# A change to a kernel

A Trainium2 kernel in Tile. Each change is traced through the code before it is run; then its result is given, and at the end why.

## The inputs

From the reference program:

~~~python
D_MODEL = 2048
BATCH = 1
SEQ = 512
DEPTH = 1
CHUNK = 64
N_BRANCH = 3
EPS = 1e-6
HG_DK = 128
HG_DV = 128
HG_WIDTH = D_MODEL // 2
HG_HEADS = HG_WIDTH // HG_DK
HG_VWIDTH = HG_HEADS * HG_DV
S5_WIDTH = D_MODEL // 2
S5_GROUP = 16
S5_GROUPS = S5_WIDTH // S5_GROUP
S5_STATE = 64
FOX_DH = 128
FOX_WIDTH = D_MODEL // 2
FOX_HEADS = FOX_WIDTH // FOX_DH
Q_BLOCK = 128
IN_SIZES = (HG_WIDTH, HG_WIDTH, HG_VWIDTH, HG_VWIDTH,
            S5_WIDTH, S5_WIDTH,
            FOX_WIDTH, FOX_WIDTH, FOX_WIDTH, FOX_HEADS, FOX_WIDTH,
            N_BRANCH * D_MODEL)
IN_WIDTH = sum(IN_SIZES)
kernel_name = 'hybrid_hgrn2_s5_fox_gated_merge'
_drawn_inputs = setup_inputs
def setup_inputs(seed: int = 0) -> dict:
    key = jax.random.key(seed)
    ks = jax.random.split(key, 24)
    f32 = jnp.float32
    nrm = lambda k, shape, s: jax.random.normal(k, shape, f32) * s
    n_idx = jnp.arange(S5_STATE, dtype=f32)
    return {
        'x': nrm(ks[0], (BATCH, SEQ, D_MODEL), 1.0),
        'norm_g': 1.0 + nrm(ks[1], (DEPTH, D_MODEL), 0.02),
        'w_in': nrm(ks[2], (DEPTH, D_MODEL, IN_WIDTH), D_MODEL ** -0.5),
        'b_gate': nrm(ks[3], (DEPTH, N_BRANCH * D_MODEL), 0.02),
        'fox_bf': jax.random.uniform(ks[4], (DEPTH, FOX_HEADS), f32, 1.0, 4.0),
        'hg_lb': nrm(ks[5], (DEPTH, HG_WIDTH), 0.1),
        'hg_norm_g': 1.0 + nrm(ks[6], (DEPTH, HG_VWIDTH), 0.02),
        's5_a_re': -0.5 + nrm(ks[7], (DEPTH, S5_GROUPS, S5_STATE), 0.01),
        's5_a_im': math.pi * n_idx + nrm(ks[8], (DEPTH, S5_GROUPS, S5_STATE), 0.01),
        's5_log_dt': jax.random.uniform(ks[9], (DEPTH, S5_GROUPS), f32, math.log(1e-3), math.log(1e-1)),
        's5_b_re': nrm(ks[10], (DEPTH, S5_GROUPS, S5_STATE, S5_GROUP), (2 * S5_GROUP) ** -0.5),
        's5_b_im': nrm(ks[11], (DEPTH, S5_GROUPS, S5_STATE, S5_GROUP), (2 * S5_GROUP) ** -0.5),
        's5_c_re': nrm(ks[12], (DEPTH, S5_GROUPS, S5_GROUP, S5_STATE), (2 * S5_STATE) ** -0.5),
        's5_c_im': nrm(ks[13], (DEPTH, S5_GROUPS, S5_GROUP, S5_STATE), (2 * S5_STATE) ** -0.5),
        's5_d': nrm(ks[14], (DEPTH, S5_WIDTH), 1.0),
        's5_w_glu': nrm(ks[15], (DEPTH, S5_WIDTH, 2 * S5_WIDTH), S5_WIDTH ** -0.5),
        'w_br_a': nrm(ks[16], (DEPTH, HG_VWIDTH, D_MODEL), HG_VWIDTH ** -0.5),
        'w_br_b': nrm(ks[17], (DEPTH, S5_WIDTH, D_MODEL), S5_WIDTH ** -0.5),
        'w_br_c': nrm(ks[18], (DEPTH, FOX_WIDTH, D_MODEL), FOX_WIDTH ** -0.5),
        'w_out': nrm(ks[19], (DEPTH, D_MODEL, D_MODEL), D_MODEL ** -0.5),
        'final_g': 1.0 + nrm(ks[20], (D_MODEL,), 0.02),
    }
def setup_inputs(seed=0):
    import zlib
    import numpy as np
    out = dict(_drawn_inputs(seed))
    spreads = {}
    factors = {'norm_g': 3.586,
     'b_gate': 8.0,
     'hg_norm_g': 24.294,
     's5_a_re': 64.0,
     's5_a_im': 64.0,
     's5_log_dt': 64.0,
     's5_b_re': 64.0,
     's5_b_im': 64.0,
     's5_c_re': 64.0,
     's5_c_im': 64.0,
     'final_g': 8.252}
    for name, (base, spread) in spreads.items():
        noise = np.random.default_rng([zlib.crc32(name.encode()), seed]).standard_normal(out[name].shape)
        drawn = base * np.exp(spread * noise) if base else spread * noise
        out[name] = __import__('jax').numpy.asarray(drawn.astype(out[name].dtype))
    for name, factor in factors.items():
        out[name] = (out[name] * factor).astype(out[name].dtype)
    return out
~~~

## The kernel

This version passes the check below. Parts that the changes do not touch are left out, as marked.

~~~python
import math
from contextlib import ExitStack
import concourse.bass as bass
import concourse.tile as tile
from concourse import mybir
from concourse._compat import with_exitstack
F32 = mybir.dt.float32
F32R = mybir.dt.float32r
BF16 = mybir.dt.bfloat16
I32 = mybir.dt.int32
U8 = mybir.dt.uint8
AF = mybir.ActivationFunctionType
ALU = mybir.AluOpType
MULT, ADD, SUB, MAX, MIN = ALU.mult, ALU.add, ALU.subtract, ALU.max, ALU.min
P = 128
T = 512
NT = T // P
D = 2048
KD = D // P
W = 1024
KW = W // P
H = 8
EPS = 1e-6
CHUNK = 64
NCH = T // CHUNK
K2, T2 = KD // 2, T // 2
LEVELS = (1, 2, 4, 8, 16, 32, 64)
NPAIR = 32
QP = 4
NQ = NPAIR // QP
L = 4
NC = T // L
AHEAD = 200
NEG = -1.0e30
MAGIC = 12582912.0
# ... lines 36 to 41 left out
PI_CLAMP = 3.1415925
GELU_S = math.sqrt(2.0 / math.pi)
@with_exitstack
def hybrid_kernel(ctx: ExitStack, tc: tile.TileContext, a: dict, out: bass.AP, dbg=None):
    nc = tc.nc
    V, S, G, TE = nc.vector, nc.scalar, nc.gpsimd, nc.tensor
    tt, ts, stt = V.tensor_tensor, V.tensor_scalar, V.scalar_tensor_tensor
    const = ctx.enter_context(tc.tile_pool(name="const", bufs=1))
    wp = ctx.enter_context(tc.tile_pool(name="wp", bufs=2))
    ps = ctx.enter_context(tc.tile_pool(name="ps", bufs=4, space=bass.MemoryType.PSUM))
    sm = ctx.enter_context(tc.tile_pool(name="sm", bufs=4, space=bass.MemoryType.PSUM))
    def acc(name):
        return ps.tile([P, 512], F32, tag="acc", name=name)
    def small(name):
        return sm.tile([P, 512], F32, tag="small", name=name)
    def load_const(key, shape, dt=F32, pool=const):
        t = pool.tile(shape, dt, name=key + "_t")
        nc.gpsimd.dma_start(t, a[key])
        return t
    early = {}
    def split(src, hi, lo):
        S.copy(hi, src)
        tt(lo, src, hi.bitcast(F32), SUB)
    def stream(key, g, k0, nk, n, dst=None):
        if (key, g, k0) in early:
            return early.pop((key, g, k0))
        with tc.high_priority(offset=AHEAD):
            raw = wp.tile([P, nk, n], F32, tag="wraw", name="wraw", bufs=3)
            nc.sync.dma_start(raw, a[key][g][:, k0 * n:(k0 + nk) * n].rearrange("p (k n) -> p k n", k=nk))
            if dst is None:
                hi = wp.tile([P, nk, n], F32R, tag="whi", name="whi", bufs=2)
                lo = wp.tile([P, nk, n], F32R, tag="wlo", name="wlo", bufs=2)
# ... lines 74 to 76 left out
        return hi, lo
    def mm3(o, wh, wl, mh, ml, first, last, swap=False):
        if swap:
            wh, wl, mh, ml = mh, ml, wh, wl
        for i, (l_, r_) in enumerate(((wh, mh), (wh, ml), (wl, mh))):
            TE.matmul(o, l_, r_, start=first and i == 0, stop=last and i == 2)
    def proj_cm(key, g, nk_all, mh, ml, mk=acc, n=256, order=None):
        step = 1024 // n
        outs = [mk(f"{key}{g}_{c}") for c in range(n // P)]
        order = order or range(0, nk_all, step)
        for k0 in order:
            hi, lo = stream(key, g, k0, step, n)
            for c, o in enumerate(outs):
                cs = slice(c * P, (c + 1) * P)
                for k in range(step):
                    mm3(o, hi[:, k, cs], lo[:, k, cs], mh(k0 + k), ml(k0 + k),
                        k0 == order[0] and k == 0, k0 == order[-1] and k == step - 1)
        return outs
    def proj_tm(key, g, nk_all, sh, sl, n, mk=acc, step=4):
        outs = [mk(f"{key}{g}_{t}") for t in range(NT)]
        for k0 in range(0, nk_all, step):
            hi, lo = stream(key, g, k0, step, n)
            for t, o in enumerate(outs):
                for k in range(step):
                    mm3(o[:, :n], hi[:, k, :], lo[:, k, :], sh(k0 + k, t), sl(k0 + k, t),
                        k0 + k == 0, k0 + k == nk_all - 1, swap=True)
        return outs
    def rsqrt(pool, o, x, n):
        r = pool.tile([P, n], F32, tag="rsq_r", name="rsq_r")
        t = pool.tile([P, n], F32, tag="rsq_t", name="rsq_t")
        S.activation(r, x, AF.Ln)
        S.activation(r, r, AF.Exp, scale=-0.5)
        tt(t, r, r, MULT)
        tt(t, t, x, MULT)
        ts(t, t, -0.5, 1.5, MULT, ADD)
        tt(o, r, t, MULT)
    def cmul(o_r, o_i, a_r, a_i, b_r, b_i, t1, t2):
        tt(t1, a_r, b_r, MULT)
        tt(t2, a_i, b_i, MULT)
        tt(o_r, t1, t2, SUB)
        tt(t1, a_r, b_i, MULT)
        tt(t2, a_i, b_r, MULT)
        tt(o_i, t1, t2, ADD)
    def use_ln_exp():
        tc.keep_in_program_order(S.preload_act_table_set("natural_log_exp_and_others"))
    ident = const.tile([P, P], F32, name="ident")
    nc.scalar.dma_start(ident, a["c_ident"])
    ones = const.tile([P, P], F32, name="ones")
    V.memset(ones, 1.0)
    use_ln_exp()
    L_, R_ = "left", "right"
    def pool(name, side):
        cm = tc.tile_pool(name=name, bufs=1, side=side)
        return cm.__enter__(), lambda: cm.__exit__(None, None, None)
    par = const.tile([P, 3, NPAIR], F32, name="par")
    nc.scalar.dma_start(par, a["s5_par"])
    dcol = const.tile([32, NPAIR], F32, name="dcol")
    nc.scalar.dma_start(dcol, a["s5_dskip"])
    bg = const.tile([P, 3, KD], F32, name="bg")
    nc.scalar.dma_start(bg, a["b_gate"])
    hp = ctx.enter_context(tc.tile_pool(name="hp", bufs=1))
    dp = ctx.enter_context(tc.tile_pool(name="dp", bufs=1, space=bass.MemoryType.DRAM))
    hT_hi = hp.tile([P, KD, T], F32R, tag="h0", name="hT_hi")
    hT_lo = hp.tile([P, KD, T], F32R, tag="h1", name="hT_lo")
    tf, end_tf = pool("tf", R_)
    T_hi = [tf.tile([P, K2, T2], F32R, name=f"T_hi{i}") for i in range(4)]
    T_lo = [tf.tile([P, K2, T2], F32R, name=f"T_lo{i}") for i in range(4)]
    xp, end_xp = pool("xp", R_)
    ng = const.tile([P, KD], F32, name="ng")
    xs = [xp.tile([P, D], F32, name=f"x{t}") for t in range(NT)]
    with tc.high_priority():
        for t in range(NT):
            nc.sync.dma_start(xs[t], a["x"][t * P:(t + 1) * P, :])
    nc.scalar.dma_start(ng, a["norm_g"])
    for t in range(NT):
        sq = T_lo[3].rearrange("p k t -> p (k t)")
        ss = xp.tile([P, 1], F32, name="ss", bufs=2)
        rs = xp.tile([P, 1], F32, name="rs", bufs=2)
        S.activation(sq, xs[t], AF.Square, accum_out=ss)
        ts(ss, ss, 1.0 / D, EPS, MULT, ADD)
        rsqrt(xp, rs, ss, 1)
        ts(xs[t], xs[t], rs, None, MULT)
    for k in (0, K2):
        raw = wp.tile([P, 4, 256], F32, tag="wraw", name="wraw", bufs=3)
        tc.keep_in_program_order(nc.sync.dma_start(
            raw, a["w_sg"][0][:, k * 256:(k + 4) * 256].rearrange("p (k n) -> p k n", k=4)))
        hi = wp.tile([P, 4, 256], F32R, tag="whi", name="whi", bufs=2)
        lo = wp.tile([P, 4, 256], F32R, tag="wlo", name="wlo", bufs=2)
        split(raw, hi, lo)
        early["w_sg", 0, k] = hi, lo
    for k0 in range(K2):
        hf = []
        for k in (k0, k0 + K2):
            pt = small("pt")
            for t in range(NT):
                TE.transpose(pt[:, t * P:(t + 1) * P], xs[t][:, k * P:(k + 1) * P], ident)
            hi = S.activation(hT_hi[:, k], pt, AF.Copy, scale=ng[:, k:k + 1])
            lo = stt(hT_lo[:, k], pt, ng[:, k:k + 1], hT_hi[:, k].bitcast(F32), MULT, SUB)
            if k == 0:
                tc.keep_in_program_order(hi)
                tc.keep_in_program_order(lo)
            f = xp.tile([P, T], F32, tag="hf", name="hf", bufs=2)
            S.activation(f, pt, AF.Copy, scale=ng[:, k:k + 1])
            hf.append(f)
        b11, b12, b21, b22 = (f[:, i * T2:(i + 1) * T2] for f in hf for i in range(2))
        t1, t2, t3, t4 = ts_ = [xp.tile([P, T2], F32, name=f"t{i}") for i in range(4)]
        for o, x, y in ((t1, b12, b11), (t3, b22, b12), (t2, b22, t1), (t4, t2, b21)):
            G.tensor_tensor(o, x, y, SUB)
        for i, t_ in enumerate(ts_):
            S.copy(T_hi[i][:, k0], t_)
            tt(T_lo[i][:, k0], t_, T_hi[i][:, k0].bitcast(F32), SUB)
    end_xp()
    ts(bg, bg, 0.5, None, MULT)
    def hh(k):
        return hT_hi[:, k, :]
    def hl(k):
        return hT_lo[:, k, :]
    def hth(k, t):
        return hT_hi[:, k, t * P:(t + 1) * P]
    def htl(k, t):
        return hT_lo[:, k, t * P:(t + 1) * P]
    kept = {}
    sw, end_sw = pool("sw", R_)
    def keep(key, g, t_):
        d = kept[key, g] = dp.tile([P, 2, T], F32, name=f"keep_{key}{g}")
        nc.scalar.dma_start(d.rearrange("p i t -> p (i t)"), t_)
    def fetch(pl, key, g, i=None, tag="kept", bufs=2):
        with tc.high_priority(offset=AHEAD):
            t_ = pl.tile([P, 2, T] if i is None else [P, T], F32, tag=tag, name=tag, bufs=bufs)
            nc.gpsimd.dma_start(t_, kept[key, g] if i is None else kept[key, g][:, i])
        return t_
    def silu2(key, g, z, o=None):
        o = o or sw.tile([P, 2, T], F32, tag="z", name="z", bufs=2)
        for c in range(2):
            th = sw.tile([P, T], F32, name="th")
            S.activation(th, z[c], AF.Tanh, scale=0.5)
            stt(o[:, c], th, 1.0, z[c], ADD, MULT)
        keep(key, g, o.rearrange("p c t -> p (c t)"))
    def gate(n, g, z):
        for c in range(2):
            d = 2 * g + c
            S.activation(z[:, c], z[:, c], AF.Tanh, scale=0.5, bias=bg[:, "abc".index(n), d:d + 1])
        keep("mg" + n, g, z.rearrange("p c t -> p (c t)"))
    count = {"form": 0, "prod": 0}
    def strassen(key, g, n=256, slots=False):
        def bh(j, l):
            ks, tl_ = slice(j * K2, (j + 1) * K2), slice(l * T2, (l + 1) * T2)
            return hT_hi[:, ks, tl_], hT_lo[:, ks, tl_]
        a_ = {}
        gt = G.tensor_tensor
        def raw(i, j):
            if j not in a_:
                a_[j] = t_ = sw.tile([P, K2 * 256], F32, name="raw", bufs=3)
                if n == 256:
                    nc.sync.dma_start(t_, a[key][g][:, j * K2 * 256:(j + 1) * K2 * 256])
                    t_ = t_.rearrange("p (k i n) -> p i k n", i=2, n=P)
                else:
                    t_ = t_.rearrange("p (i k n) -> p i k n", i=2, n=P)
                    for b in range(2):
                        nc.sync.dma_start(t_[:, b], a[key][2 * g + b][:, j * K2 * P:(j + 1) * K2 * P]
                                          .rearrange("p (k n) -> p k n", n=P))
                a_[j] = t_
            return a_[j][:, i]
        def sum_(n, x, y, op, o=None):
            a_[n] = wp.tile([P, K2, P], F32, tag="wraw", name=n, bufs=3) if o is None else o
            gt(a_[n], x, y, op)
        def form(n):
            if n == "s2":
                sum_("s1", raw(1, 0), raw(1, 1), ADD)
                sum_("s2", a_["s1"], raw(0, 0), SUB)
            elif n == "s3":
                sum_("s3", raw(0, 0), raw(1, 0), SUB)
            elif n == "s4":
                sum_("s4", raw(0, 1), a_["s2"], SUB, a_["s2"])
            src = raw(*n) if isinstance(n, tuple) else a_[n]
            pl = sw if count["form"] % 3 == 2 else wp
            count["form"] += 1
            nb = 1 if pl is sw else 2
            hi = pl.tile([P, K2, P], F32R, tag="whi", name="whi", bufs=nb)
            lo = pl.tile([P, K2, P], F32R, tag="wlo", name="wlo", bufs=nb)
            split(src, hi, lo)
            return hi, lo
        def prod(n, b):
            with tc.high_priority(offset=AHEAD):
                hi, lo = form(n)
            count["prod"] += 1
            o = (acc if count["prod"] % 2 else small)("r")[:, :T2]
            for k in range(K2):
                mm3(o, hi[:, k], lo[:, k], b[0][:, k], b[1][:, k], k == 0, k == K2 - 1)
            return o
        def tf_(i):
            return T_hi[i], T_lo[i]
        def half(nm):
            return sw.tile([P, T2], F32, tag=nm, name=nm)
        p1, u2, u3 = half("p1"), half("u2"), half("u3")
        o = sw.tile([P, 2, T], F32, tag="z", name="z", bufs=2)
        def end(i, l, x, y, op):
            if slots:
                d = o[:, i].rearrange("p (t c) -> p c t", t=L)[:, l * (NC // 2):(l + 1) * (NC // 2)]
                x, y = (v.rearrange("p (c t) -> p c t", t=L) for v in (x, y))
            else:
                d = o[:, i, l * T2:(l + 1) * T2]
            tt(d, x, y, op)
        S.copy(p1, prod((0, 0), bh(0, 0)))
        tt(u2, p1, prod("s2", tf_(1)), ADD)
        end(0, 0, p1, prod((0, 1), bh(1, 0)), ADD)
# ... lines 283 to 286 left out
        end(1, 1, u3, r, ADD)
        end(1, 0, u3, prod((1, 1), tf_(3)), SUB)
        end(0, 1, u4, prod("s4", bh(1, 1)), ADD)
        return o
    for g in range(KW // 2):
        if g < 3:
            silu2("sg", g, proj_cm("w_sg", g, KD, hh, hl, order=(0, 8, 4, 12)))
        else:
            z = strassen("w_sg", g)
            silu2("sg", g, [z[:, 0], z[:, 1]], z)
    for n in "cba":
        for g in range(KD // 2):
            gate(n, g, strassen("w_mg" + n, g))
    for key in ("hf", "hq", "hg", "fg", "su"):
        for g in range(KW // 2):
            z = strassen("w_" + key, g, 256 if key == "su" else P, slots=key == "su")
            if key in ("hg", "fg"):
                silu2(key, g, [z[:, 0], z[:, 1]], z)
            else:
                keep(key, g, z.rearrange("p c t -> p (c t)"))
    end_sw()
    end_tf()
    def s5_gen(sp, y_s):
        N = NPAIR
        def tl(nm, shape=None, **kw):
            return sp.tile(shape or [P, N], F32, name=nm, **kw)
        Z = [tl(f"Z{i}", [P, QP, L, 2, 16]) for i in range(2)]
        CA = [tl(f"CA{i}", [P, QP, L + 1, 2, 16]) for i in range(2)]
        TZ = tl("TZ", [P, QP, L, 32])
        EX = [tl(f"EX{i}", [P, QP, NC + 1]) for i in range(2)]
        for z in Z + CA + [TZ] + EX:
            G.memset(z, 0.0)
        ar, ai, ld = par[:, 0, :], par[:, 1, :], par[:, 2, :]
        n_, r_, p_, t_ = tl("n_"), tl("r_"), tl("p_"), tl("t_")
        k_ = sp.tile([P, N], I32, name="k_")
        def exp_exact(o, x):
            ts(r_, x, -300.0, 300.0, MAX, MIN)
            ts(n_, r_, LOG2E, MAGIC, MULT, ADD)
            ts(n_, n_, MAGIC, None, SUB)
            stt(r_, n_, -LN2_HI, r_, MULT, ADD)
            stt(r_, n_, -LN2_LO, r_, MULT, ADD)
            ts(p_, r_, 1.0 / 5040, None, MULT)
            for c in (720, 120, 24, 6, 2, 1):
                stt(p_, p_, 1.0 / c, r_, ADD, MULT)
            ts(p_, p_, 1.0, None, ADD)
            for i in range(2):
                ts(t_, n_, -126.0, 127.0, MAX, MIN)
                tt(n_, n_, t_, SUB)
                ts(k_, t_, 127.0, 8388608.0, ADD, MULT)
                tt(o if i else p_, p_, k_.bitcast(F32), MULT)
        dt_, mag, ang = tl("dt_"), tl("mag"), tl("ang")
        exp_exact(dt_, ld)
# ... lines 339 to 356 left out
        t1, t2 = tl("t1"), tl("t2")
# ... lines 358 to 377 left out
        NU = 7
        u_r, u_i = tl("u_r", [P, NU, N]), tl("u_i", [P, NU, N])
        w_r, w_i, v_r, v_i = tl("w_r"), tl("w_i"), tl("v_r"), tl("v_i")
        def unit(o_r, o_i, x_r, x_i):
            tt(t1, x_r, x_r, MULT)
            tt(t2, x_i, x_i, MULT)
            tt(t1, t1, t2, ADD)
            ts(t1, t1, -0.5, 1.5, MULT, ADD)
            tt(o_r, x_r, t1, MULT)
            tt(o_i, x_i, t1, MULT)
# ... lines 388 to 395 left out
        def su(q):
            U = tl("U", [P, QP, NC], bufs=2)
            z = kept["su", q // 2][:, q % 2].rearrange("(j r) (t c) -> t r j c", j=QP, t=L)
            for t in range(L):
                nc.gpsimd.dma_start(U[32 * (L - 1 - t):32 * (L - t)], z[t])
            return U
        def out_(q, ga):
            pt = small("s5yt")
            for t in range(L):
                TE.transpose(pt[:, t * P:(t + 1) * P], ga[:, t * P:(t + 1) * P], ident)
            S.activation(y_s[:, q].rearrange("p (c t) -> p t c", t=L),
                         pt.rearrange("p (t c) -> p t c", t=L), AF.Copy, scale=0.5)
        TA, TB = tl("TA", [P, QP, NC]), tl("TB", [P, QP, NC])
        def tables(q):
# ... lines 410 to 438 left out
            PH = [tl(f"PH{i}", [P, QP, NC]) for i in range(2)]
# ... lines 440 to 453 left out
        def matrices(q):
            js = slice(q * QP, (q + 1) * QP)
            VIN = [tl(f"VIN{i}", [P, QP, P]) for i in range(2)]
# ... lines 457 to 477 left out
        for q in range(NQ + 1):
# ... lines 479 to 485 left out
            VIN = matrices(q)
# ... lines 487 to 493 left out
            WV = [tl(f"WV{i}", [P, QP, NC]) for i in range(2)]
# ... lines 495 to 520 left out
    def fox_gen(fp, c_s):
        tri = load_const("c_tri", [P, P], pool=fp)
        cmask = load_const("c_cmask", [P, P], pool=fp)
        cmask_bf = fp.tile([P, P], BF16, name="cmask_bf")
        ident_bf = fp.tile([P, P], BF16, name="ident_bf")
        V.tensor_copy(cmask_bf, cmask)
        V.tensor_copy(ident_bf, ident)
        bf = fp.tile([P, H], F32, name="bf")
        nc.gpsimd.dma_start(bf, a["fox_bf"].partition_broadcast(P))
        scale = float(P) ** -0.5
        def values(p):
            v_ps = proj_tm("w_fv", p, KD, hth, htl, 258)
            v_s = fp.tile([P, NT, 256], F32, name="v_s", bufs=2)
            fx = fp.tile([P, NT, 2], F32, name="fx")
# ... lines 535 to 537 left out
            ls, z, z2, pl = (fp.tile([P, NT, 2], F32, name=n, bufs=2) for n in ("ls", "lz", "lz2", "lp"))
# ... lines 539 to 550 left out
            lsp = fp.tile([P, NT, 2], F32, name="lsp", bufs=2)
# ... lines 552 to 556 left out
        def queries(h):
            q_ps, = proj_cm("w_fq", h, KD, hh, hl, n=P)
            q_s = fp.tile([P, T], F32, name="q_s", bufs=2)
            S.activation(q_s, q_ps, AF.Copy, scale=scale)
            return q_s
        def keys(h):
            k_ps, = proj_cm("w_fk", h, KD, hh, hl, n=P)
            k_s = fp.tile([P, T], F32, name="k_s", bufs=2)
            S.copy(k_s, k_ps)
            return k_s
# ... lines 567 to 572 left out
        for h in range(H):
# ... lines 574 to 576 left out
            if i == 0:
# ... lines 578 to 581 left out
                ct = fp.tile([P, NT, 2], F32, name="ct")
                V.tensor_copy(ct, pc[:, 0:8].rearrange("p (t h) -> p t h", h=2))
            dg = fp.tile([P, NT, P], F32, name="dg")
# ... lines 585 to 587 left out
            pr = [fp.tile([P, (t + 1) * P], F32, name=f"pr{t}") for t in range(NT)]
            mx = fp.tile([P, NT], F32, name="mx")
            sums = fp.tile([P, NT], F32, name="sums")
# ... lines 591 to 613 left out
            PT = [fp.tile([P, T - j * P], F32, name=f"PT{j}") for j in range(NT)]
# ... lines 615 to 628 left out
    def hgrn_gen(gp, a_s):
        reset = load_const("c_reset", [P, T], pool=gp)
        lm = gp.tile([P, len(LEVELS), P], U8, name="lm")
        for n0 in (0, 4):
            n = min(4, len(LEVELS) - n0)
            lmf = gp.tile([P, T], F32, tag="X", name="lmf", bufs=3)
# ... lines 635 to 638 left out
        lb, tmp, a_lb, l1m, dlm = (gp.tile([P, H], F32, name=n) for n in ("lb", "lbt", "a_lb", "l1m", "dlm"))
# ... lines 640 to 649 left out
        S.activation(l1m, lb, AF.Ln, scale=-1.0, bias=1.0)
        tt(dlm, l1m, a_lb, SUB)
        def t5(nm, **kw):
            return gp.tile([P, T], F32, tag=nm, name=nm, **kw)
        def decays(h):
# ... lines 655 to 668 left out
            F = t5("F", bufs=2)
            V.tensor_tensor_scan(F, reset, ls, 0.0, MULT, ADD)
            return k, F
        ts(hng, hng, 0.5, None, MULT)
        def queries(h):
            return fetch(gp, "hq", h // 2, h % 2, tag="q")
        def gates(h):
            return fetch(gp, "hg", h // 2, h % 2, tag="gs")
        nxt = decays(0), queries(0), gates(0)
        for h in range(H):
# ... lines 679 to 682 left out
            more = h + 1 < H
            if more:
                kF = decays(h + 1)
            ST = gp.tile([P, NT, P], F32, name="ST", bufs=2)
            pd = small("hpd")
            for t in range(NT):
                sl = slice(t * P, (t + 1) * P)
                TE.matmul(pd[:, sl], k[:, sl], q[:, sl], start=True, stop=True)
            tt(ST, pd.rearrange("p (t s) -> p t s", t=NT),
               ident.unsqueeze(1).to_broadcast([P, NT, P]), MULT)
            def level(n, X):
                pl = small("hpl")
                for t in range(NT):
                    sl = slice(t * P, (t + 1) * P)
                    TE.matmul(pl[:, sl], X[:, sl], X[:, sl], start=True, stop=True)
                V.copy_predicated(ST, lm[:, n, :].unsqueeze(1).to_broadcast([P, NT, P]),
                                  pl.rearrange("p (t s) -> p t s", t=NT))
            for n, b in enumerate(LEVELS[:-1]):
                nb = T // (2 * b)
                X, E = t5("X", bufs=3), t5("E", bufs=2)
                v = lambda t_: t_.rearrange("p (n h b) -> p n h b", h=2, b=b)
                Fv, Xv, Ev = v(F), v(X), v(E)
                mid = Fv[:, :, 0, b - 1:b].to_broadcast([P, nb, b])
                tt(Ev[:, :, 0], mid, Fv[:, :, 0], SUB)
                tt(Ev[:, :, 1], Fv[:, :, 1], mid, SUB)
                S.activation(E, E, AF.Exp)
                tt(Xv[:, :, 0], Ev[:, :, 0], v(k)[:, :, 0], MULT)
                tt(Xv[:, :, 1], Ev[:, :, 1], v(q)[:, :, 1], MULT)
                level(n, X)
                if n == 2 and more:
                    q_ = queries(h + 1)
            if more:
                g_ = gates(h + 1)
            yield
            c3 = lambda t_: t_.rearrange("p (c s) -> p c s", s=CHUNK)
            F3 = c3(F)
            eL = gp.tile([P, NCH, 1], F32, name="eL")
            S.activation(eL, F3[:, :, CHUNK - 1:], AF.Exp)
            Kd, Qd, X = t5("X", bufs=3), t5("X", bufs=3), t5("E", bufs=2)
            tt(c3(Kd), F3[:, :, CHUNK - 1:].to_broadcast([P, NCH, CHUNK]), F3, SUB)
            S.activation(Kd, Kd, AF.Exp)
            S.activation(Qd, F, AF.Exp)
            tt(Kd, Kd, k, MULT)
            tt(Qd, Qd, q, MULT)
            v = lambda t_: t_.rearrange("p (n h s) -> p n h s", h=2, s=CHUNK)
            V.tensor_copy(v(X)[:, :, 0], v(Kd)[:, :, 0])
            V.tensor_copy(v(X)[:, :, 1], v(Qd)[:, :, 1])
# ... lines 730 to 733 left out
            for c, o in ((3, 2), (7, 6)):
                ts(Q3[:, c], Q3[:, c], eL[:, o], None, MULT)
            po = small("hpo")
            for j in (0, 2):
                TE.matmul(po[:, j * P:(j + 1) * P], Kd[:, j * P:(j + 1) * P],
                          Qd[:, (j + 1) * P:(j + 2) * P], start=True, stop=True)
            S1 = gp.tile([P, 2, P], F32, name="S1")
            S.copy(S1, po.rearrange("p (n h s) -> p n h s", h=2, s=P)[:, :, 0])
            ee = gp.tile([P, 2, 1], F32, name="ee")
            tt(ee[:, 0], eL[:, 2], eL[:, 3], MULT)
            tt(ee[:, 1], eL[:, 4], eL[:, 5], MULT)
            KQ = t5("X", bufs=3)
# ... lines 746 to 751 left out
            ts(Q2[:, P:], Qd[:, 384:512], ee[:, 1], None, MULT)
            p2 = small("hp2")
            for j in range(2):
                TE.matmul(p2[:, j * 256:(j + 1) * 256], K2[:, j * P:(j + 1) * P], Q2, start=True, stop=True)
            S2 = gp.tile([P, 2, 2, P], F32, name="S2")
            S.copy(S2, p2.rearrange("p (j i s) -> p j i s", j=2, i=2))
            def blk(s_, t):
                if t == s_:
                    return ST[:, t]
                if t == s_ + 1 and s_ != 1:
                    return S1[:, s_ // 2]
                return S2[:, s_, t - 2]
            pout = small("hpout")
            for t in range(NT):
                for s_ in range(t + 1):
                    TE.matmul(pout[:, t * P:(t + 1) * P], blk(s_, t), v_s[:, s_, i * P:(i + 1) * P],
                              start=s_ == 0, stop=s_ == t)
            if more:
                nxt = kF, q_, g_
            sq, o_s = t5("E", bufs=2), t5("E", bufs=2)
            ss = gp.tile([P, NT], F32, name="oss")
            rs = gp.tile([P, NT], F32, name="ors")
            for t in range(NT):
                sl = slice(t * P, (t + 1) * P)
                S.activation(sq[:, sl], pout[:, sl], AF.Square, accum_out=ss[:, t:t + 1])
            ts(ss, ss, 1.0 / P, EPS, MULT, ADD)
            rsqrt(gp, rs, ss, NT)
            tt(o_s.rearrange("p (t s) -> p t s", t=NT), pout.rearrange("p (t s) -> p t s", t=NT),
               rs.unsqueeze(2).to_broadcast([P, NT, P]), MULT)
            pt = small("hpt")
            for t in range(NT):
                sl = slice(t * P, (t + 1) * P)
                TE.transpose(pt[:, sl], o_s[:, sl], ident)
            stt(a_s[:, h], pt, hng[:, hc], gs, MULT, MULT)
            yield
    cy, end_cy = pool("cy", L_)
    c_s = cy.tile([P, KW, T], F32, tag="s0", name="c_s")
    y_s = cy.tile([P, KW, T], F32, tag="s1", name="y_s")
    def hgrn_values(p):
        v_ps = proj_tm("w_hi", p, KD, hth, htl, 256)
        v_s = wp.tile([P, NT, 256], F32, tag="wraw", name="hv", bufs=3)
        for t in range(NT):
            S.copy(v_s[:, t], v_ps[t][:, 0:256])
        keep("hi", p, v_s.rearrange("p t n -> p (t n)"))
    fp, end_fp = pool("fox", L_)
    sp, end_sp = pool("s5", R_)
    s5, fox = s5_gen(sp, y_s), fox_gen(fp, c_s)
    for o in "fsfsf" + "fsffsffsfs" * H:
        next(s5 if o == "s" else fox, None)
    for g in (fox, s5):
        for _ in g:
            pass
    end_sp()
    end_fp()
    def split_branch(o, src):
        for k in range(KW):
            split(src[:, k], o[:, 0, k], o[:, 1, k])
        return lambda k: o[:, 0, k], lambda k: o[:, 1, k]
    def branch():
        return hp.tile([P, 2, KW, T], F32R, tag="h0", name="branch")
    def merge(pl, key, bh, bl, first=False):
        for g in range(KD // 2):
            th = fetch(pl, "mg" + key, g)
            b_ps = proj_cm("w_br" + key, g, KW, bh, bl)
            for c in range(2):
                d = 2 * g + c
                stt(th[:, c], th[:, c], 1.0, b_ps[c], ADD, MULT)
                if first:
                    S.activation(mer[:, d], th[:, c], AF.Copy, scale=0.5)
                else:
                    stt(mer[:, d], th[:, c], 0.5, mer[:, d], MULT, ADD)
            yield
    def glu_and_merges(pl):
        yield from merge(pl, "c", *split_branch(branch(), c_s), first=True)
        yh, yl = split_branch(branch(), y_s)
        b_s = cy.tile([P, KW, T], F32, tag="s1", name="b_s")
        for g in range(KW // 2):
            p2 = fetch(pl, "sg", g)
            z1 = proj_cm("w_glu1", g, KW, yh, yl)
            yield
            z2 = proj_cm("w_glu2", g, KW, yh, yl)
            for c in range(2):
                th = pl.tile([P, T], F32, tag="th", name="th", bufs=2)
                S.activation(th, z2[c], AF.Tanh, scale=0.5)
                stt(th, th, 1.0, z1[c], ADD, MULT)
                stt(b_s[:, 2 * g + c], th, 0.25, p2[:, c], MULT, MULT)
            yield
        yield from merge(pl, "b", *split_branch(branch(), b_s))
    mer = hp.tile([P, KD, T], F32, tag="h1", name="mer")
    kp, end_kp = pool("kp", R_)
    gp, end_gp = pool("hg", R_)
    rest = glu_and_merges(kp)
    next(rest)
    a_s = cy.tile([P, KW, T], F32, tag="s0", name="a_s")
    hgrn = hgrn_gen(gp, a_s)
    for o in "grgrr" * H:
        next(hgrn if o == "g" else rest, None)
    end_gp()
    for _ in rest:
        pass
    end_kp()
    lp, end_lp = pool("lp", R_)
    m_lo = lp.tile([P, KD, T], F32R, name="m_lo")
    br, end_br = pool("br", R_)
    for _ in merge(br, "a", *split_branch(br.tile([P, 2, KW, T], F32R, name="branch_a"), a_s)):
        pass
    end_br()
    m_hi = hp.tile([P, KD, T], F32R, tag="h0", name="m_hi")
    for k in range(KD):
        split(mer[:, k], m_hi[:, k], m_lo[:, k])
    end_cy()
    op, end_op = pool("op", R_)
    fg = op.tile([P, D], F32, name="fg")
    nc.gpsimd.dma_start(fg, a["final_g"].partition_broadcast(P))
    xo = [op.tile([P, D], F32, name=f"xo{t}") for t in range(NT)]
    for t in range(NT):
        nc.gpsimd.dma_start(xo[t], a["x"][t * P:(t + 1) * P, :])
    use_ln_exp()
    mh = lambda k, t: m_hi[:, k, t * P:(t + 1) * P]
    ml = lambda k, t: m_lo[:, k, t * P:(t + 1) * P]
    NG = D // 512
    ss = [op.tile([P, NG], F32, name=f"ss{t}") for t in range(NT)]
    def finish(t, g, o_ps):
        sl = slice(g * 512, (g + 1) * 512)
        sq = op.tile([P, 512], F32, name="sq", bufs=2)
        tt(xo[t][:, sl], o_ps, xo[t][:, sl], ADD)
        S.activation(sq, xo[t][:, sl], AF.Square, accum_out=ss[t][:, g:g + 1])
    for g in range(NG - 1):
        o_ps = proj_tm("w_out", g, KD, mh, ml, 512, step=2, mk=acc if g % 2 else small)
        for t in range(NT):
            finish(t, g, o_ps[t])
    wl, end_wl = pool("wl", L_)
    wl_hi = hp.tile([P, KD, 512], F32R, tag="h1", name="wl_hi")
    wl_lo = wl.tile([P, KD, 512], F32R, name="wl_lo")
    for k in range(0, KD, 2):
        stream("w_out", NG - 1, k, 2, 512, dst=(wl_hi[:, k:k + 2], wl_lo[:, k:k + 2]))
    for t in range(NT):
        o_ps = acc(f"o_last{t}")
        for k in range(KD):
            mm3(o_ps, wl_hi[:, k], wl_lo[:, k], mh(k, t), ml(k, t), k == 0, k == KD - 1, swap=True)
        finish(t, NG - 1, o_ps)
        s1 = op.tile([P, 1], F32, name="s1", bufs=2)
        rs = op.tile([P, 1], F32, name="rs", bufs=2)
        tt(ss[t][:, 0:2], ss[t][:, 0:2], ss[t][:, 2:4], ADD)
        tt(s1, ss[t][:, 0:1], ss[t][:, 1:2], ADD)
        ts(s1, s1, 1.0 / D, EPS, MULT, ADD)
        rsqrt(op, rs, s1, 1)
        for i in range(2):
            sl = slice(i * (D // 2), (i + 1) * (D // 2))
            stt(xo[t][:, sl], xo[t][:, sl], rs, fg[:, sl], MULT, MULT)
            (nc.scalar if i else nc.sync).dma_start(out[t * P:(t + 1) * P, sl], xo[t][:, sl])
    end_wl()
    end_op()
    end_lp()
_COLS = {}
_off = 0
for _n, _w in (("hq", 1024), ("hf", 1024), ("hi", 1024), ("hg", 1024), ("su", 1024), ("sg", 1024),
               ("fq", 1024), ("fk", 1024), ("fv", 1024), ("ff", 8), ("fg", 1024),
               ("mga", 2048), ("mgb", 2048), ("mgc", 2048)):
    _COLS[_n] = (_off, _w)
    _off += _w
def _layout(inp):
    import numpy as np
    def f(n):
        return np.asarray(inp[n])
    def blocks(w, n):
        k, m = w.shape
        return np.ascontiguousarray(w.reshape(k // P, P, m // n, n).transpose(2, 1, 0, 3).reshape(m // n, P, -1))
    w_in = f("w_in")[0]
    def cols(n):
        o, w = _COLS[n]
        return w_in[:, o:o + w]
    r = {}
    r["x"] = f("x")[0]
    r["norm_g"] = f("norm_g")[0].reshape(KD, P).T
    r["final_g"] = f("final_g")
    r["fox_bf"] = f("fox_bf")[0]
    r["b_gate"] = f("b_gate")[0].reshape(3, KD, P).transpose(2, 0, 1)
    r["hg_lb"] = f("hg_lb")[0].reshape(H, P).T
    r["hg_norm_g"] = f("hg_norm_g")[0].reshape(H, P).T
# ... lines 932 to 944 left out
    def gp(v):
        return v.reshape(NPAIR, 2, 64).transpose(1, 2, 0).reshape(P, NPAIR)
# ... lines 947 to 961 left out
def kernel(**inputs):
# ... lines 963 to 967 left out
    args = {k[3:]: nc.dram_tensor(k, v.shape, mybir.dt.from_np(v.dtype), kind="ExternalInput").ap()
            for k, v in arrays.items()}
    out = nc.dram_tensor("out_0", (T, D), F32, kind="ExternalOutput").ap()
# ... lines 971 to 975 left out
~~~

## The check

Each version is built for the chip and then run in the instruction-level simulator with its race detector on. The run must end, and the outputs must be finite and agree with the reference within bounds. A version can fail by a data race, a semaphore race, a deadlock, NaN or inf, wrong values, a read of memory that it has not written, or a refusal by the build. The simulator fills memory that was never written with NaN and refuses most reads of bytes that still belong to an earlier tile. Tile gives a tile its slot at its first write; tiles of one tag take their slots in the order in which the code first writes them, while other ready work may be reordered; a deadlock over slots is found when the kernel is built.

## Change 1, to the kernel above

~~~diff
--- before.py
+++ after.py
@@ -133,7 +133,6 @@
     dcol = const.tile([32, NPAIR], F32, name="dcol")
     nc.scalar.dma_start(dcol, a["s5_dskip"])
     bg = const.tile([P, 3, KD], F32, name="bg")
-    nc.scalar.dma_start(bg, a["b_gate"])
     hp = ctx.enter_context(tc.tile_pool(name="hp", bufs=1))
     dp = ctx.enter_context(tc.tile_pool(name="dp", bufs=1, space=bass.MemoryType.DRAM))
     hT_hi = hp.tile([P, KD, T], F32R, tag="h0", name="hT_hi")
@@ -143,50 +142,55 @@
     T_lo = [tf.tile([P, K2, T2], F32R, name=f"T_lo{i}") for i in range(4)]
     xp, end_xp = pool("xp", R_)
     ng = const.tile([P, KD], F32, name="ng")
-    xs = [xp.tile([P, D], F32, name=f"x{t}") for t in range(NT)]
+    xs = xp.tile([P, NT, D], F32, name="xs")
     with tc.high_priority():
         for t in range(NT):
-            nc.sync.dma_start(xs[t], a["x"][t * P:(t + 1) * P, :])
+            nc.sync.dma_start(xs[:, t], a["x"][t * P:(t + 1) * P, :])
     nc.scalar.dma_start(ng, a["norm_g"])
     for t in range(NT):
-        sq = T_lo[3].rearrange("p k t -> p (k t)")
-        ss = xp.tile([P, 1], F32, name="ss", bufs=2)
-        rs = xp.tile([P, 1], F32, name="rs", bufs=2)
-        S.activation(sq, xs[t], AF.Square, accum_out=ss)
+        sq = T_lo[t].rearrange("p k t -> p (k t)")
+        ss = xp.tile([P, 1], F32, name="ss", bufs=NT)
+        rs = xp.tile([P, 1], F32, name="rs", bufs=NT)
+        S.activation(sq, xs[:, t], AF.Square, accum_out=ss)
         ts(ss, ss, 1.0 / D, EPS, MULT, ADD)
         rsqrt(xp, rs, ss, 1)
-        ts(xs[t], xs[t], rs, None, MULT)
+        for q in range(4):
+            sl = slice(q * 512, (q + 1) * 512)
+            last = ts(xs[:, t, sl], xs[:, t, sl], rs, None, MULT)
+    tc.keep_in_program_order(last)
     for k in (0, K2):
         raw = wp.tile([P, 4, 256], F32, tag="wraw", name="wraw", bufs=3)
         tc.keep_in_program_order(nc.sync.dma_start(
             raw, a["w_sg"][0][:, k * 256:(k + 4) * 256].rearrange("p (k n) -> p k n", k=4)))
         hi = wp.tile([P, 4, 256], F32R, tag="whi", name="whi", bufs=2)
         lo = wp.tile([P, 4, 256], F32R, tag="wlo", name="wlo", bufs=2)
-        split(raw, hi, lo)
+        tc.keep_in_program_order(S.copy(hi, raw))
+        tc.keep_in_program_order(tt(lo, raw, hi.bitcast(F32), SUB))
         early["w_sg", 0, k] = hi, lo
-    for k0 in range(K2):
-        hf = []
-        for k in (k0, k0 + K2):
-            pt = small("pt")
-            for t in range(NT):
-                TE.transpose(pt[:, t * P:(t + 1) * P], xs[t][:, k * P:(k + 1) * P], ident)
-            hi = S.activation(hT_hi[:, k], pt, AF.Copy, scale=ng[:, k:k + 1])
-            lo = stt(hT_lo[:, k], pt, ng[:, k:k + 1], hT_hi[:, k].bitcast(F32), MULT, SUB)
-            if k == 0:
-                tc.keep_in_program_order(hi)
-                tc.keep_in_program_order(lo)
-            f = xp.tile([P, T], F32, tag="hf", name="hf", bufs=2)
-            S.activation(f, pt, AF.Copy, scale=ng[:, k:k + 1])
-            hf.append(f)
-        b11, b12, b21, b22 = (f[:, i * T2:(i + 1) * T2] for f in hf for i in range(2))
-        t1, t2, t3, t4 = ts_ = [xp.tile([P, T2], F32, name=f"t{i}") for i in range(4)]
-        for o, x, y in ((t1, b12, b11), (t3, b22, b12), (t2, b22, t1), (t4, t2, b21)):
-            G.tensor_tensor(o, x, y, SUB)
-        for i, t_ in enumerate(ts_):
-            S.copy(T_hi[i][:, k0], t_)
-            tt(T_lo[i][:, k0], t_, T_hi[i][:, k0].bitcast(F32), SUB)
-    end_xp()
-    ts(bg, bg, 0.5, None, MULT)
+    def b_half(k, l):
+        return xs[:, 2 * l:2 * l + 2, k * P:(k + 1) * P]
+    for k in [k0 + d for k0 in (0, 4) for d in (*range(4), *range(K2, K2 + 4))]:
+        pt = small("pt")
+        for t in range(NT):
+            TE.transpose(pt[:, t * P:(t + 1) * P], xs[:, t, k * P:(k + 1) * P], ident)
+        hi = S.activation(hT_hi[:, k], pt, AF.Copy, scale=ng[:, k:k + 1])
+        lo = stt(hT_lo[:, k], pt, ng[:, k:k + 1], hT_hi[:, k].bitcast(F32), MULT, SUB)
+        if k == 0:
+            tc.keep_in_program_order(hi)
+            tc.keep_in_program_order(lo)
+        S.activation(xs[:, :, k * P:(k + 1) * P], pt.rearrange("p (t n) -> p t n", t=NT), AF.Copy,
+                     scale=ng[:, k:k + 1])
+    def h_sums():
+        tp = lambda v: v.rearrange("p (l n) -> p l n", l=2)
+        for k in range(K2):
+            b11, b12, b21, b22 = (b_half(k + K2 * j, l) for j in range(2) for l in range(2))
+            t1, t2, t3, t4 = ts_ = [xp.tile([P, T2], F32, name=f"t{i}") for i in range(4)]
+            for o, x, y in ((t1, b12, b11), (t3, b22, b12), (t2, b22, tp(t1)), (t4, tp(t2), b21)):
+                G.tensor_tensor(tp(o), x, y, SUB)
+            for i, t_ in enumerate(ts_):
+                S.copy(T_hi[i][:, k], t_)
+                tt(T_lo[i][:, k], t_, T_hi[i][:, k].bitcast(F32), SUB)
+    nc.scalar.dma_start(bg, a["b_gate"])
     def hh(k):
         return hT_hi[:, k, :]
     def hl(k):
@@ -196,7 +200,6 @@
     def htl(k, t):
         return hT_lo[:, k, t * P:(t + 1) * P]
     kept = {}
-    sw, end_sw = pool("sw", R_)
     def keep(key, g, t_):
         d = kept[key, g] = dp.tile([P, 2, T], F32, name=f"keep_{key}{g}")
         nc.scalar.dma_start(d.rearrange("p i t -> p (i t)"), t_)
@@ -205,10 +208,9 @@
             t_ = pl.tile([P, 2, T] if i is None else [P, T], F32, tag=tag, name=tag, bufs=bufs)
             nc.gpsimd.dma_start(t_, kept[key, g] if i is None else kept[key, g][:, i])
         return t_
-    def silu2(key, g, z, o=None):
-        o = o or sw.tile([P, 2, T], F32, tag="z", name="z", bufs=2)
+    def silu2(key, g, z, o):
         for c in range(2):
-            th = sw.tile([P, T], F32, name="th")
+            th = gw.tile([P, T], F32, name="th")
             S.activation(th, z[c], AF.Tanh, scale=0.5)
             stt(o[:, c], th, 1.0, z[c], ADD, MULT)
         keep(key, g, o.rearrange("p c t -> p (c t)"))
@@ -217,6 +219,15 @@
             d = 2 * g + c
             S.activation(z[:, c], z[:, c], AF.Tanh, scale=0.5, bias=bg[:, "abc".index(n), d:d + 1])
         keep("mg" + n, g, z.rearrange("p c t -> p (c t)"))
+    gw, end_gw = pool("gw", L_)
+    for g in range(3):
+        z = gw.tile([P, 2, T], F32, tag="z", name="z", bufs=2)
+        silu2("sg", g, proj_cm("w_sg", g, KD, hh, hl, order=(0, 8, 4, 12)), z)
+        if g == 0:
+            h_sums()
+    end_xp()
+    ts(bg, bg, 0.5, None, MULT)
+    sw, end_sw = pool("sw", R_)
     count = {"form": 0, "prod": 0}
     def strassen(key, g, n=256, slots=False):
         def bh(j, l):
@@ -269,7 +280,7 @@
         def half(nm):
             return sw.tile([P, T2], F32, tag=nm, name=nm)
         p1, u2, u3 = half("p1"), half("u2"), half("u3")
-        o = sw.tile([P, 2, T], F32, tag="z", name="z", bufs=2)
+        o = gw.tile([P, 2, T], F32, tag="z", name="z", bufs=2)
         def end(i, l, x, y, op):
             if slots:
                 d = o[:, i].rearrange("p (t c) -> p c t", t=L)[:, l * (NC // 2):(l + 1) * (NC // 2)]
@@ -288,12 +299,8 @@
         end(1, 0, u3, prod((1, 1), tf_(3)), SUB)
         end(0, 1, u4, prod("s4", bh(1, 1)), ADD)
         return o
-    for g in range(KW // 2):
-        if g < 3:
-            silu2("sg", g, proj_cm("w_sg", g, KD, hh, hl, order=(0, 8, 4, 12)))
-        else:
-            z = strassen("w_sg", g)
-            silu2("sg", g, [z[:, 0], z[:, 1]], z)
+    z = strassen("w_sg", 3)
+    silu2("sg", 3, [z[:, 0], z[:, 1]], z)
     for n in "cba":
         for g in range(KD // 2):
             gate(n, g, strassen("w_mg" + n, g))
@@ -306,6 +313,7 @@
                 keep(key, g, z.rearrange("p c t -> p (c t)"))
     end_sw()
     end_tf()
+    end_gw()
     def s5_gen(sp, y_s):
         N = NPAIR
         def tl(nm, shape=None, **kw):
@@ -709,8 +717,10 @@
                 tt(Xv[:, :, 0], Ev[:, :, 0], v(k)[:, :, 0], MULT)
                 tt(Xv[:, :, 1], Ev[:, :, 1], v(q)[:, :, 1], MULT)
                 level(n, X)
-                if n == 2 and more:
-                    q_ = queries(h + 1)
+                if n == 2:
+                    if more:
+                        q_ = queries(h + 1)
+                    yield
             if more:
                 g_ = gates(h + 1)
             yield
@@ -778,6 +788,7 @@
             rsqrt(gp, rs, ss, NT)
             tt(o_s.rearrange("p (t s) -> p t s", t=NT), pout.rearrange("p (t s) -> p t s", t=NT),
                rs.unsqueeze(2).to_broadcast([P, NT, P]), MULT)
+            yield
             pt = small("hpt")
             for t in range(NT):
                 sl = slice(t * P, (t + 1) * P)
@@ -796,13 +807,11 @@
     fp, end_fp = pool("fox", L_)
     sp, end_sp = pool("s5", R_)
     s5, fox = s5_gen(sp, y_s), fox_gen(fp, c_s)
-    for o in "fsfsf" + "fsffsffsfs" * H:
+    for o in "fssfssfs" + "fsffsffsfs" * (H - 1):
         next(s5 if o == "s" else fox, None)
-    for g in (fox, s5):
-        for _ in g:
-            pass
+    for _ in s5:
+        pass
     end_sp()
-    end_fp()
     def split_branch(o, src):
         for k in range(KW):
             split(src[:, k], o[:, 0, k], o[:, 1, k])
@@ -815,14 +824,11 @@
             b_ps = proj_cm("w_br" + key, g, KW, bh, bl)
             for c in range(2):
                 d = 2 * g + c
-                stt(th[:, c], th[:, c], 1.0, b_ps[c], ADD, MULT)
-                if first:
-                    S.activation(mer[:, d], th[:, c], AF.Copy, scale=0.5)
-                else:
-                    stt(mer[:, d], th[:, c], 0.5, mer[:, d], MULT, ADD)
+                stt(mer[:, d] if first else th[:, c], th[:, c], 1.0, b_ps[c], ADD, MULT)
+                if not first:
+                    tt(mer[:, d], th[:, c], mer[:, d], ADD)
             yield
     def glu_and_merges(pl):
-        yield from merge(pl, "c", *split_branch(branch(), c_s), first=True)
         yh, yl = split_branch(branch(), y_s)
         b_s = cy.tile([P, KW, T], F32, tag="s1", name="b_s")
         for g in range(KW // 2):
@@ -836,30 +842,35 @@
                 stt(th, th, 1.0, z1[c], ADD, MULT)
                 stt(b_s[:, 2 * g + c], th, 0.25, p2[:, c], MULT, MULT)
             yield
+        yield from merge(pl, "c", *split_branch(branch(), c_s), first=True)
         yield from merge(pl, "b", *split_branch(branch(), b_s))
     mer = hp.tile([P, KD, T], F32, tag="h1", name="mer")
+    ap, end_ap = pool("ap", R_)
+    a_s = ap.tile([P, KW, T], F32, name="a_s")
     kp, end_kp = pool("kp", R_)
+    rest = glu_and_merges(kp)
+    for o in "rfrfrf":
+        next(fox if o == "f" else rest)
+    end_fp()
     gp, end_gp = pool("hg", R_)
-    rest = glu_and_merges(kp)
-    next(rest)
-    a_s = cy.tile([P, KW, T], F32, tag="s0", name="a_s")
     hgrn = hgrn_gen(gp, a_s)
-    for o in "grgrr" * H:
+    for o in "grgrgr" * H:
         next(hgrn if o == "g" else rest, None)
     end_gp()
     for _ in rest:
         pass
     end_kp()
-    lp, end_lp = pool("lp", R_)
+    end_cy()
+    lp, end_lp = pool("lp", L_)
     m_lo = lp.tile([P, KD, T], F32R, name="m_lo")
     br, end_br = pool("br", R_)
     for _ in merge(br, "a", *split_branch(br.tile([P, 2, KW, T], F32R, name="branch_a"), a_s)):
         pass
     end_br()
+    end_ap()
     m_hi = hp.tile([P, KD, T], F32R, tag="h0", name="m_hi")
     for k in range(KD):
         split(mer[:, k], m_hi[:, k], m_lo[:, k])
-    end_cy()
     op, end_op = pool("op", R_)
     fg = op.tile([P, D], F32, name="fg")
     nc.gpsimd.dma_start(fg, a["final_g"].partition_broadcast(P))
@@ -874,8 +885,9 @@
     def finish(t, g, o_ps):
         sl = slice(g * 512, (g + 1) * 512)
         sq = op.tile([P, 512], F32, name="sq", bufs=2)
-        tt(xo[t][:, sl], o_ps, xo[t][:, sl], ADD)
+        stt(xo[t][:, sl], o_ps, 0.5, xo[t][:, sl], MULT, ADD)
         S.activation(sq, xo[t][:, sl], AF.Square, accum_out=ss[t][:, g:g + 1])
+        tt(xo[t][:, sl], xo[t][:, sl], fg[:, sl], MULT)
     for g in range(NG - 1):
         o_ps = proj_tm("w_out", g, KD, mh, ml, 512, step=2, mk=acc if g % 2 else small)
         for t in range(NT):
@@ -896,10 +908,13 @@
         tt(s1, ss[t][:, 0:1], ss[t][:, 1:2], ADD)
         ts(s1, s1, 1.0 / D, EPS, MULT, ADD)
         rsqrt(op, rs, s1, 1)
-        for i in range(2):
-            sl = slice(i * (D // 2), (i + 1) * (D // 2))
-            stt(xo[t][:, sl], xo[t][:, sl], rs, fg[:, sl], MULT, MULT)
-            (nc.scalar if i else nc.sync).dma_start(out[t * P:(t + 1) * P, sl], xo[t][:, sl])
+        for i in range(4):
+            sl = slice(i * 512, (i + 1) * 512)
+            if i % 2:
+                S.activation(xo[t][:, sl], xo[t][:, sl], AF.Copy, scale=rs)
+            else:
+                ts(xo[t][:, sl], xo[t][:, sl], rs, None, MULT)
+            (nc.scalar if i % 2 else nc.sync).dma_start(out[t * P:(t + 1) * P, sl], xo[t][:, sl])
     end_wl()
     end_op()
     end_lp()
~~~

### Trace

1. Hunks in order.
   - The load of `bg` moves to after the transposes.
   - `xs` becomes one tile `[P, NT, D]`; `sq` uses `T_lo[t]`; `ss`/`rs` get bufs=4; the scaling is cut into four 512-column pieces, the last one pinned.
   - The early split is pinned; the transpose loop gets a new order of k, and the scaled result goes back into `xs`; `h_sums` forms the T tiles.
   - `sw` opens later; pool `gw` (left side) holds `z` and `th`; three `w_sg` groups run before `end_xp()`.
   - `end_gw()` is added after `end_tf()`.
   - `hgrn_gen` gains a `yield` at `n == 2` and one before `pt = small("hpt")`.
   - The fox/s5 driver strings change; fox is finished beside `rest`.
   - `merge` loses its 0.5 factors; merge c moves after the GLU.
   - `a_s` moves to pool `ap`; the driver becomes `"grgrgr" * H`; `end_cy` and `lp` move, and `end_ap` is added.
   - `finish` gains 0.5 and the multiply by `fg`; the final scaling is split four ways.

2. Norm part. At t=0, `S.activation(sq, xs[:, t], ...)` writes 2048 elements into `T_lo[0]`, whose shape is 8*256 = 2048. At t=3 it is `T_lo[3]`. These bytes are written again by `h_sums`, a write after a write within one tile, which Tile tracks. The four slices 0..512 up to 1536..2048 cover D.

3. Transpose loop. The k list for k0=0 is 0,1,2,3,8,9,10,11; for k0=4 it is 4..7,12..15. All 16 values occur once. Could writing `xs[:, :, k*P:(k+1)*P]` destroy something a later k reads? The transposes of another k read only their own columns, and this k's four transposes precede the write through `pt`. At k=9 the columns are 1152..1279, untouched by others. The write has shape [P,4,128] from `pt` viewed as (t n), so the shapes match. The ScalarE reads PSUM and writes SBUF, which is legal.

4. `h_sums`. `b_half(k, 0)` is `xs[:, 0:2, cols]`, tokens 0..255; `b_half(k, 1)` is tokens 256..511. The generator runs j outside l, so the order is b11, b12, b21, b22 as before. `tp(t1)` is [P,2,128], equal to the operand shape. All GpSimd operands are SBUF. T_hi and T_lo get k = 0..7 before `strassen("w_sg", 3)` reads them. `b_half` at k=7, j=1 uses block 15, written by the last trip of the loop. The T values are right.

5. `bg` is loaded in `nc.scalar.dma_start(bg, a["b_gate"])`, halved after `end_xp()`, and read first by `gate`, later in the code. The write precedes the read, so that closes.

6. Space with `xp` and `gw` both open. Bytes per partition: hT 65536; tf 65536; xs 32768; t0..t3 4096; ss, rs and the two rsqrt tiles padded to 32 each, 320; gw 8192 + 2048 = 10240; wp seven slots of at most 1032*4 = 4128, 28896; const 512+512+384+128+192+64 = 1792. The sum is 209184. The Trainium skill's SBUF page gives about 208 KiB usable, so about 3,600 remain. The printed tiles fit. Pool nesting: right side tf, xp, then sw after xp closes; left side gw above hp, closed before `cy` opens.

7. Early tiles. `early["w_sg", 0, 0]` and `early["w_sg", 0, 8]` hold both whi slots; `order=(0, 8, 4, 12)` pops both before the first new stream. The third whi needs the k0=0 matmuls done, and those need only hT blocks 0..3. No cycle is visible.

8. Fox and s5 drivers. f occurs 3 + 6*7 = 45 times, plus 3 in `"rfrfrf"`, 48 in all. `next(fox)` there has no default. Does fox have that many yields, and are its projections finished before `branch()` takes tag h0 from `hT_hi`? The yields of `fox_gen` are in left-out lines, so this is not settled and carries no weight. s5 is drained by `for _ in s5`.

9. `rest`. `branch()` for y_s comes first, then `b_s` in tag s1 after y_s is read by `split_branch`; then merge c with `first=True` writes `mer`, then merge b adds. In `merge`, `mer` now holds (tanh+1)*b, twice the old value; merges b and a add the same doubled terms, and `stt(xo[t][:, sl], o_ps, 0.5, ..., MULT, ADD)` halves after w_out. The arithmetic agrees.

10. `finish`. The square with `accum_out` reads `xo` before `tt(xo..., fg[:, sl], MULT)` overwrites it, a dependency Tile tracks. The final scaling by `rs` alone then gives x*fg*rs. `AF.Copy` with a [P,1] scale is the form already used with `ng`. This part is sound.

11. `hgrn_gen` yields, counted per head. The new `yield` under `if n == 2:` fires once in the loop over `LEVELS[:-1]`, for the last head too, since it sits outside `if more:`. The `yield` after `g_ = gates(h + 1)` is the second. The new one before `pt = small("hpt")` is the third. The one after `stt(a_s[:, h], pt, hng[:, hc], gs, MULT, MULT)` is the fourth. So there are at least 4 per head, 32 for H = 8.

12. The driver: `for o in "grgrgr" * H: next(hgrn if o == "g" else rest, None)`. Each string has three g, so 24 calls. The old string `"grgrr"` had two g for the two visible old yields, 16 calls for 16 yields, which agrees with a passing kernel and leaves no room for hidden yields. Now by hand: call 1 stops at n==2 of head 0, call 2 after `gates`, call 3 before `pt`, call 4 after `a_s[:, 0]` is written. Call 12 finishes head 2. Call 24 = 4*6 finishes head 5 and stops at its last yield.

13. Is hgrn driven anywhere else? After the loop come `end_gp()` and `for _ in rest: pass`; `rest` is `glu_and_merges(kp)` and never touches hgrn. The old tail had no drain of hgrn either. So heads 6 and 7 are never traced, and `a_s[:, 6]` and `a_s[:, 7]` have no writer: `a_s` is only written by that `stt`.

14. The reader. `split_branch(br.tile(...), a_s)` loops k in range(KW) = 0..7 and runs `S.copy(hi, src)` on `a_s[:, 6]`. `a_s` is a fresh tile in `ap`, on the right side, where the tf, sw and s5 pools lay before. Those 4096 bytes per partition either belong to an earlier tile or were never written. The read happens on every schedule. Whether NaN would appear is secondary, as the read itself is the fault.

15. Space for `gp` beside `ap`, 16384 bytes more than before: hidden tiles in `decays` and elsewhere prevent a total. Left open.

16. Weighing. The missing two heads are certain from printed lines. The open points in steps 8 and 15 rest on left-out lines and are only possible. The forecast is that the build goes through and the run is refused when merge a's split reads heads 6 and 7 of `a_s`, bytes that this tile never received.

Verdict before the run: it reads memory that it has not written, or goes out of bounds (chance of passing: 4 in 100).

### Result

The version read memory that it had not written, or went out of bounds.

~~~text
RuntimeError: Attempt to read data for sbuf tensor a_s_16317 (id: 1688) accessed memory that's potentially conflicting with
  - WV1_16266 (line 320, id: 1685)
~~~

## Trying a fix

Steps 11 to 14 found this fault: 32 yields against 24 calls. The message's a_s_16317 is their `a_s`, read over bytes of the s5 tile WV1_16266. The driver is made to supply four g per head. The dropped drain of `fox` may be the same kind of slip and returns.

~~~diff
--- before.py
+++ after.py
@@ -852,8 +852,10 @@
     for o in "rfrfrf":
         next(fox if o == "f" else rest)
+    for _ in fox:
+        pass
     end_fp()
     gp, end_gp = pool("hg", R_)
     hgrn = hgrn_gen(gp, a_s)
-    for o in "grgrgr" * H:
+    for o in "grgrgrg" * H:
         next(hgrn if o == "g" else rest, None)
     end_gp()
~~~

Eight strings with four g each give 32 calls, so the last one stops after `a_s[:, 7]` is written, before `end_gp()`. The 24 r calls stay. The drain of `fox` does nothing if 48 calls already finished it. No tile is added, and the pools were already placed in the build that ran. What remains is a slot order over shared tags, now with two g in a row, or a wrong value that the refused read hid. Chance of passing: 85 in 100.

The patched version passed the check.

The pass confirms that 32 g calls for 32 yields cure the fault; it was not run on a chip. Every `yield` of the change stays, and no more order is added than the longer string and drain give. That `fox` needed its drain was a guess at left-out lines; neither hunk was run alone. The printed lines alone show that, with every `yield` of the change kept, `hgrn` must be carried further, by more g calls or by a drain, because without either nothing writes the last two heads of `a_s`; that the drain of `fox` is needed they do not show. A drain of `hgrn` before `end_gp()` would guard against another miscount.

## Why change 1 failed

The rule comes from the code: a generator emits only what it is resumed for, so the calls must at least carry it past its last needed instruction unless a drain follows. Here that instruction stands just before the last yield, so at least as many calls as yields are needed; with the default `None`, more calls do no harm. Before the change, two visible yields per head met 2*8 = 16 calls, and that count alone protected `a_s`, since no drain followed. A chip would be harmed: the program has no instruction that writes `a_s[:, 6]` or `a_s[:, 7]`, so merge a would take stale bytes.

The trace in hindsight. The forecast was right; steps 11 to 14 decided it. One sentence of step 13 goes too far: head 6 is not wholly untraced, since head 5's pass already calls `decays(h + 1)`, `queries(h + 1)` and `gates(h + 1)` for it. Its conclusion stands, because the `stt` that writes `a_s[:, 6]` and `a_s[:, 7]` is not reached.

The recount agrees: 209184 bytes and about 3,600 spare in step 6, 45 plus 3 fox calls in step 8, and 16 old calls in step 12.

Steps 8 and 15 rested on left-out lines and stayed open. The runs settle two points for this build: `next(fox ...)` without a default raised no stop, and the pools fitted. Whether 48 calls finish `fox` cannot be read from the printed lines, and the patched version drains it. Whether fox's projections are done before `branch()` takes tag h0 cannot be read from the printed lines; the patched version keeps the three `rest` and `fox` turns and passes. The arithmetic of steps 9 and 10 is not shown by the failing run, but the patched version carries it unchanged and its outputs agree with the reference.

To carry over. When a change adds a `yield` to a generator that emits instructions, count yields per head against the driver's `next` calls, and check that either those calls or a drain carry the generator past its last write before its output tile is read.
